# A change to a kernel

A Trainium2 kernel in raw Bass. Each change is traced through the code before it is run; then its result is given, and at the end why.

## The inputs

From the reference program:

~~~python
D_MODEL = 1024
BATCH = 1
SEQ = 512
DEPTH = 2
D_MIX = 1024
MLA_HEADS = 8
QK_NOPE = 64
QK_ROPE = 32
QK_HEAD = QK_NOPE + QK_ROPE
V_HEAD = 64
Q_LORA = 384
KV_LORA = 256
MLA_WIDTH = MLA_HEADS * V_HEAD
ROPE_THETA = 10000.0
Q_BLOCK = 128
POOL_WINDOWS = (2, 4, 8, 16)
POOL_GROUPS = len(POOL_WINDOWS)
POOL_WIDTH = D_MIX - MLA_WIDTH
POOL_GROUP_DIM = POOL_WIDTH // POOL_GROUPS
D_IN = Q_LORA + KV_LORA + QK_ROPE + POOL_WIDTH
D_FF = 2816
EPS = 1e-6
kernel_name = "hybrid_mla_pool_macaron_encoder"
_drawn_inputs = setup_inputs
def setup_inputs(seed: int = 0) -> dict:
    key = jax.random.key(seed)
    ks = jax.random.split(key, 20)
    f32 = jnp.float32
    def w(k, shape, fan_in):
        return jax.random.normal(k, shape, f32) * (fan_in ** -0.5)
    def gain(k, shape):
        return 1.0 + 0.02 * jax.random.normal(k, shape, f32)
    return {
        "x": jax.random.normal(ks[0], (BATCH, SEQ, D_MODEL), f32),
        "ffn1_norm": gain(ks[1], (DEPTH, D_MODEL)),
        "ffn1_w_gu": w(ks[2], (DEPTH, D_MODEL, 2 * D_FF), D_MODEL),
        "ffn1_w_down": w(ks[3], (DEPTH, D_FF, D_MODEL), D_FF),
        "mix_norm": gain(ks[4], (DEPTH, D_MODEL)),
        "w_in": w(ks[5], (DEPTH, D_MODEL, D_IN), D_MODEL),
        "q_lat_norm": gain(ks[6], (DEPTH, Q_LORA)),
        "kv_lat_norm": gain(ks[7], (DEPTH, KV_LORA)),
        "w_uq": w(ks[8], (DEPTH, Q_LORA, MLA_HEADS * QK_HEAD), Q_LORA),
        "w_uk": w(ks[9], (DEPTH, KV_LORA, MLA_HEADS * QK_NOPE), KV_LORA),
        "w_uv": w(ks[10], (DEPTH, KV_LORA, MLA_HEADS * V_HEAD), KV_LORA),
        "q_norm": gain(ks[11], (DEPTH, QK_HEAD)),
        "k_norm": gain(ks[12], (DEPTH, QK_HEAD)),
        "w_pool": w(ks[13], (DEPTH, POOL_GROUPS, POOL_GROUP_DIM, POOL_GROUP_DIM), POOL_GROUP_DIM),
        "pool_scale": gain(ks[14], (DEPTH, POOL_WIDTH)),
        "w_out": w(ks[15], (DEPTH, D_MIX, D_MODEL), D_MIX),
        "ffn2_norm": gain(ks[16], (DEPTH, D_MODEL)),
        "ffn2_w_gu": w(ks[17], (DEPTH, D_MODEL, 2 * D_FF), D_MODEL),
        "ffn2_w_down": w(ks[18], (DEPTH, D_FF, D_MODEL), D_FF),
    }
def setup_inputs(seed=0):
    import zlib
    import numpy as np
    out = dict(_drawn_inputs(seed))
    spreads = {}
    factors = {'ffn1_norm': 4.879,
     'mix_norm': 3.926,
     'q_lat_norm': 8.0,
     'kv_lat_norm': 8.0,
     'q_norm': 8.0,
     'k_norm': 8.0,
     'pool_scale': 4.023,
     'ffn2_norm': 6.246}
    for name, (base, spread) in spreads.items():
        noise = np.random.default_rng([zlib.crc32(name.encode()), seed]).standard_normal(out[name].shape)
        drawn = base * np.exp(spread * noise) if base else spread * noise
        out[name] = __import__('jax').numpy.asarray(drawn.astype(out[name].dtype))
    for name, factor in factors.items():
        out[name] = (out[name] * factor).astype(out[name].dtype)
    return out
~~~

## The kernel

This version passes the check below. Parts that the changes do not touch are left out, as marked.

~~~python
from contextlib import ExitStack
import concourse.bass as bass
from concourse import mybir
F32 = mybir.dt.float32
F32R = mybir.dt.float32r
ACT = mybir.ActivationFunctionType
ALU = mybir.AluOpType
AX_X = mybir.AxisListType.X
P = 128
EPS = 1e-6
QK_NOPE, QK_ROPE, V_HEAD = 64, 32, 64
QK = QK_NOPE + QK_ROPE
PAD = 8
RING = 2
BANKS = 4
def build_trunk(nc, x_in, ffn1_norm, ffn1_w_gu, ffn1_w_down, mix_norm, w_in, q_lat_norm, kv_lat_norm,
                w_uq, w_uk, w_uv, q_norm, k_norm, w_pool, pool_scale, w_out,
                ffn2_norm, ffn2_w_gu, ffn2_w_down, rope_cos, rope_sin, pool_edge, y_out):
    _, S, D = x_in.shape
    DEPTH = ffn1_w_gu.shape[0]
    F = ffn1_w_down.shape[1]
    QL, KVL = w_uq.shape[1], w_uk.shape[1]
    HEADS = w_uq.shape[2] // QK
    PG = w_pool.shape[1]
    DT, TT, FT = D // P, S // P, F // P
    QT, KT = QL // P, KVL // P
    CAT = HEADS * V_HEAD // P
    O_KV, O_PE, O_POOL = QL, QL + KVL, QL + KVL + QK_ROPE
# ... lines 29 to 32 left out
    FFN_PAIRS = FT + len(CHUNKS) * DT // 2
    MIX_PAIRS, OUT_PAIRS = 8, DT // 2
    MIX_GROUPS = 10 + 4 + 4 + 6 + 4
    PAIR_MIX = FFN_PAIRS
# ... lines 37 to 39 left out
    GROUP_MIX = 2 * FFN_PAIRS
    GROUP_UK = GROUP_MIX + 10
    GROUP_UV, GROUP_UQ, GROUP_POOL = GROUP_UK + 4, GROUP_UK + 8, GROUP_UK + 14
    GROUP_OUT = GROUP_MIX + MIX_GROUPS
    GROUP_FFN2 = GROUP_OUT + 2 * DT
    GROUPS = GROUP_FFN2 + 2 * FFN_PAIRS
    ACT_GROUPS = GROUP_POOL - GROUP_UK
    DVE_GROUPS = GROUPS - ACT_GROUPS
    assert PAIRS % RING == 0 and PAIR_MIX % RING == 0 and PAIR_FFN2 % RING == 0
    assert GROUPS % BANKS == 0 and GROUP_MIX % BANKS == 0 and GROUP_FFN2 % BANKS == 0 and GROUP_OUT % BANKS == 0
    NORMS = 5
    N_FFN1, N_MIX, N_KVL, N_QL, N_FFN2 = range(NORMS)
    V_FFN1, V_MIX, V_FFN2 = 0, DT, 2 * DT
    V_KVL = 3 * DT
    V_QL = V_KVL + KT
    V_PS = V_QL + QT
    V_QN, V_KN, V_QPE, V_KPE = V_PS + PG, V_PS + PG + 1, V_PS + PG + 2, V_PS + PG + 3
    VECS = V_KPE + 1
# ... lines 58 to 61 left out
    with ExitStack() as ctx:
        TB = 4 * S
# ... lines 64 to 67 left out
        def place(name, shape, dt, at=None):
            size = 4
            for n in shape[1:]:
                size *= n
            if at is None:
                at = used[0]
                used[0] += (size + 31) // 32 * 32
                assert used[0] <= arena_bytes, name
            return nc.alloc_sbuf_tensor_at(name, shape, dt, offset=base + at), at
        w_raw = [place(f"w_raw{b}", [P, 2048], F32)[0] for b in range(RING)]
        w_hi = [place(f"w_hi{b}", [P, 2048], F32R)[0] for b in range(RING)]
        w_lo = [place(f"w_lo{b}", [P, 2048], F32R)[0] for b in range(RING)]
# ... lines 80 to 92 stand in the diff
        gate = [place(f"gate{i}", [P, S], F32, at_q + i * TB)[0] for i in range(2)]
        up = [place(f"up{i}", [P, S], F32, at_q + (2 + i) * TB)[0] for i in range(2)]
        silu = [place(f"silu{i}", [P, S], F32, at_q + (4 + i) * TB)[0] for i in range(2)]
        hid = [place(f"hid{i}", [P, S], F32, at_q + (6 + i) * TB)[0] for i in range(2)]
        PW = S + 2 * PAD
        zp, _ = place("zp", [P, PG, PW], F32, at_q)
        win_a, _ = place("win_a", [P, PW], F32, at_q + 4 * 4 * PW)
        win_b, _ = place("win_b", [P, PW], F32, at_q + 5 * 4 * PW)
        win_s, _ = place("win_s", [P, PW], F32, at_q + 6 * 4 * PW)
        assert 7 * 4 * PW <= HEADS * TB
        x_tok, _ = place("x_tok", [P, TT, D], F32, at_k)
        y_tok, _ = place("y_tok", [P, TT, D], F32, at_k)
        prob, at_a = place("prob", [P, 2, TT, S], F32)
        z, _ = place("z", [P, QT + KT, S], F32, at_a)
        q_pe, _ = place("q_pe", [P, 2, S], F32, at_a)
        rot_a, _ = place("rot_a", [P, S], F32, at_a + 2 * TB)
        rot_b, _ = place("rot_b", [P, S], F32, at_a + 3 * TB)
        k_pe, _ = place("k_pe", [P, S], F32, at_a + 5 * TB)
        sumsq_l = [place(f"sumsq_l{i}", [P, S], F32, at_a + (6 + i) * TB)[0] for i in range(2)]
        cos_t, _ = place("cos_t", [P, S], F32)
        sin_t, _ = place("sin_t", [P, S], F32)
        k_rot, _ = place("k_rot", [P, S], F32)
        rstd_x, _ = place("rstd_x", [P, S], F32)
        rstd_l, _ = place("rstd_l", [P, S], F32)
        sumsq_x, _ = place("sumsq_x", [P, S], F32)
        square, _ = place("square", [P, S], F32)
        ones, _ = place("ones", [P, P], F32)
        ident, _ = place("ident", [P, P], F32)
        gain_rows, _ = place("gain_rows", [P, P], F32)
        gains, _ = place("gains", [P, P], F32)
        gains_qk, _ = place("gains_qk", [P, DEPTH], F32)
        edge, _ = place("edge", [P, PG, 2 * PAD], F32)
        eps_t, _ = place("eps_t", [P, 2], F32)
        k_rstd, _ = place("k_rstd", [P, HEADS * TT], F32)
        q_rstd, _ = place("q_rstd", [P, HEADS * TT], F32)
        row_max, _ = place("row_max", [P, 2, TT], F32)
        neg_max, _ = place("neg_max", [P, 2, TT], F32)
        row_sum, _ = place("row_sum", [P, 2, TT], F32)
        row_inv, _ = place("row_inv", [P, 2, TT], F32)
        psum = ctx.enter_context(nc.psum_tensor("psum", [P, 8, S], F32))
        bank = [psum[:, i, :] for i in range(8)]
        SUMS, SPREAD, TRANS, OUT = 4, 5, 4, 7
        def sem(name):
            return ctx.enter_context(nc.semaphore(name))
# ... lines 137 to 140 left out
        raw_loaded = [sem(f"raw_loaded{b}") for b in range(RING)]
        hi_split, lo_split = sem("hi_split"), sem("lo_split")
        acc_done, evac_done, evac_act = sem("acc_done"), sem("evac_done"), sem("evac_act")
        x_done, xg_hi_done, xg_lo_done = sem("x_done"), sem("xg_hi_done"), sem("xg_lo_done")
        pool_step = sem("pool_step")
        sumsq_done, sums_done, rms_done, rstd_done = sem("sumsq_done"), sem("sums_done"), sem("rms_done"), sem("rstd_done")
        silu_done, hid_done, h_hi_done, h_lo_done = sem("silu_done"), sem("hid_done"), sem("h_hi_done"), sem("h_lo_done")
# ... lines 148 to 156 stand in the diff
        inv_done, prob_done, prob_dve, trans_done = sem("inv_done"), sem("prob_done"), sem("prob_dve"), sem("trans_done")
        pt_hi_done, pt_lo_done, pt_used = sem("pt_hi_done"), sem("pt_lo_done"), sem("pt_used")
        o_hi_done, o_lo_done = sem("o_hi_done"), sem("o_lo_done")
        C_TRANS, C_PTLO, C_PTUSED, C_OLO = 2 * TT, 3, TT, 1
        def rows(w):
            return w.rearrange("l (k p) n -> l p k n", p=P)
        def gain(l, c):
            return gains[:, bass.ds(l * VECS + c, 1)]
        def pairs_of(buf, width, blocks=8, at=0):
# ... lines 166 to 177 left out
        def wait_evac(eng, l, g, back=0):
            start, add = (g, 0) if isinstance(g, int) else g
            if GROUP_UK <= start - back < GROUP_POOL:
                eng.wait_ge(evac_act, l * ACT_GROUPS + start - back - GROUP_UK + 1)
            else:
                skipped = ACT_GROUPS if start - back >= GROUP_POOL else 0
                eng.wait_ge(evac_done, l * DVE_GROUPS + (start - back - skipped + 1 + BANKS) + add)
# ... lines 185 to 196 left out
            return out
        def wait_x(eng, l, n, d):
            if n == 0:
                eng.wait_ge(x_done, d + 1)
# ... lines 201 to 207 stand in the diff
            for t in range(TT):
                sp.dma_start(x_tok[:, t, :], x_in[0, t * P:(t + 1) * P, :]).then_inc(x_loaded, 16)
            sp.dma_start(cos_t[:, :], rope_cos).then_inc(const_loaded, 16)
            sp.dma_start(sin_t[:, :], rope_sin).then_inc(const_loaded, 16)
            sp.dma_start(edge[:, :, :].rearrange("p g n -> p (g n)"), pool_edge).then_inc(const_loaded, 16)
            def wait_free(l, p):
                sp.wait_ge(lo_split, l * PAIRS + p + 1)
            def load_columns(l, p, b, w, r0, blocks, col, width=256):
                wait_free(l, p)
                half = blocks // 2
                dst = pairs_of(w_raw[b], width, blocks)
                for k in (half, 0):
                    sp.dma_start(dst[:, k:k + half, :],
                                 rows(w)[l, :, r0 + k:r0 + k + half, col]).then_inc(raw_loaded[b], 16)
            def load_ffn(l, p0, w_gu, w_down):
                for c, n in enumerate(CHUNKS):
# ... lines 224 to 227 left out
                    with sp.Fori(0, DT // 4) as i:
                        for b in range(2):
                            load_columns(l, pc + n + 2 * i + b, b, w_down, f0 // P, n,
                                         bass.ds(512 * i + 256 * b, 256))
            with sp.Fori(0, DEPTH) as l:
# ... lines 233 to 245 stand in the diff
                    sp.dma_start(w_raw[p % RING][:, at:at + 1024].rearrange("p (k n) -> p k n", k=KT),
                                 rows(w)[l]).then_inc(raw_loaded[p % RING], 16)
                p += 1
                wait_free(l, p)
                for k in range(2):
                    sp.dma_start(w_raw[p % RING][:, 1024 * k:1024 * k + HEADS * QK],
                                 rows(w_uq)[l, :, k, :]).then_inc(raw_loaded[p % RING], 16)
# ... lines 253 to 257 left out
                for n in range(OUT_PAIRS):
                    r0, c0 = (CAT, 0)[n // 2], 512 * (n % 2)
# ... lines 260 to 266 left out
        def _(act):
# ... lines 268 to 289 left out
            def split_hi_at(l, p):
                split_hi(l, p % RING, 32 * (p // RING + 1), used_at(p - RING) if p >= RING else None, p)
            def rms(l, n, dst, width):
                act.wait_ge(sums_done, l * NORMS + n + 1)
                nc.scalar.activation(dst[:, :], bank[SUMS][:, :], ACT.Sqrt, bias=eps_t[:, 0:1],
                                     scale=1.0 / width).then_inc(rms_done, 1)
# ... lines 296 to 334 left out
                gain_x(0, 0, V_FFN1, d)
            with act.Fori(0, DEPTH) as l:
                for p in range(RING):
                    split_hi_at(l, p)
# ... lines 339 to 354 stand in the diff
                    act.wait_ge(acc_done, l * GROUPS + g + 1)
                    for dst, rows_ in parts:
# ... lines 357 to 406 stand in the diff
                        last = nc.scalar.activation(h_hi[0:QK, o + s:o + s + 1, :], src[0:QK, ix, :], ACT.Copy)
                    last.then_inc(qk_hi, 1)
                def exponent(h, s, t):
                    act.wait_ge(trans_done, l * 32 + 4 * h + 4)
                    act.wait_ge(neg_done, l * 16 + 2 * h + t // 2 + 1)
                    col = bass.ds(4 * h + t, 1)
                    nc.scalar.activation(prob[:, s, t, :], bank[t][:, :], ACT.Exp, bias=neg_max[:, s, t:t + 1],
                                         scale=q_rstd[:, col], accum_out=row_sum[:, s, t:t + 1]).then_inc(exp_done, 1)
# ... lines 415 to 421 left out
                def head_pair(hp, last):
                    for s in range(2):
# ... lines 424 to 440 left out
                        nc.scalar.activation(xg_hi[64 * s:64 * s + 64, bass.ds(CAT + hp, 1), :],
                                             bank[OUT][64 * s:64 * s + 64, :].rearrange("p (o s) -> p o s", o=1),
                                             ACT.Copy).then_inc(o_hi_done, 1)
                act.wait_ge(q_filled, l * HEADS + HEADS)
                for h in range(2):
# ... lines 446 to 451 stand in the diff
                for t in range(TT):
                    exponent(0, 0, t)
                with act.Fori(0, HEADS // 2 - 1) as hp:
                    head_pair(hp, False)
# ... lines 456 to 466 left out
        def _(pe):
# ... lines 468 to 481 left out
            def mm3(out, whi, wlo, xhi, xlo, first, last):
                nc.tensor.matmul(out, whi, xhi, start=first, stop=False)
                nc.tensor.matmul(out, whi, xlo, start=False, stop=False)
                return nc.tensor.matmul(out, wlo, xhi, start=False, stop=last)
            def wait_pair(l, p):
                pe.wait_ge(lo_split, l * PAIRS + p + 1 + RING)
            def wait_bank(l, g):
                wait_evac(pe, l, g, BANKS)
            def sums(l, n, src):
                pe.wait_ge(sumsq_done, l * NORMS + n + 1)
                if n == N_QL:
                    pe.wait_ge(rms_done, l * NORMS + n)
                nc.tensor.matmul(bank[SUMS][:, :], ones[:, :], src[:, :], start=True, stop=True).then_inc(sums_done, 1)
# ... lines 495 to 531 left out
                                            range(n), wait_h if b + j == 0 else nothing, blocks=n)
            with pe.Fori(0, DEPTH) as l:
                ffn(l, 0, 0, 0, N_FFN1, 0)
                g = GROUP_MIX
# ... lines 536 to 550 stand in the diff
                pe.wait_ge(lat_lo, l * (QT + KT) + KT)
                for r in range(4):
                    wait_bank(l, GROUP_UK + r)
                    for k in range(KT):
                        c0 = 512 * k + P * r
# ... lines 556 to 561 stand in the diff
                        c_hi, c_lo = (h[:, k, t * P:(t + 1) * P] for h in (h_hi, h_lo))
# ... lines 563 to 614 stand in the diff
                    p = PAIR_OUT + 2 * half + d // 4
                    if d % 4 == 0:
# ... lines 617 to 633 stand in the diff
                    if first:
                        wait_bank(l, GROUP_OUT + DT + t)
                    else:
                        pe.wait_ge(exp_done, l * 32 + 4 * h - 4 + t + 1)
                    mm3(bank[t][:, :], h_hi[0:QK, s, t * P:(t + 1) * P], h_lo[0:QK, s, t * P:(t + 1) * P],
                        h_hi[0:QK, 2 + s, :], h_lo[0:QK, 2 + s, :], True, True).then_inc(scores_done, 1)
# ... lines 640 to 695 left out
        def _(dve):
# ... lines 697 to 721 left out
            def split_lo(l, p, b):
                dve.wait_ge(hi_split, l * PAIRS + p + 1 + RING)
                for (src, dst), (_, hi) in zip(split_parts(p, w_raw[b], w_lo[b]), split_parts(p, w_raw[b], w_hi[b])):
                    last = V.tensor_tensor(dst, src, hi.bitcast(F32), ALU.subtract)
                last.then_inc(lo_split, 1)
            def split_lo_at(l, p):
                split_lo(l, p, p % RING)
# ... lines 729 to 733 left out
            def rstd(l, n, dst):
                dve.wait_ge(rms_done, l * NORMS + n + 1)
                V.reciprocal(dst[:, :], dst[:, :]).then_inc(rstd_done, 1)
            def wait_rstd(l, n):
                dve.wait_ge(rstd_done, l * NORMS + n + 1)
# ... lines 739 to 788 left out
            with dve.Fori(0, DEPTH) as l:
# ... lines 790 to 797 left out
                rstd(l, N_MIX, rstd_x)
                wait_rstd(l, N_MIX)
                M = GROUP_MIX
                ALL = slice(0, P)
# ... lines 802 to 835 stand in the diff
                    link(V.stream_shuffle(tmp, scaled, swap))
# ... lines 837 to 886 stand in the diff
                    dve.wait_ge(scores_done, l * 32 + 4 * h + t + n)
                    V.reduce_max(row_max[:, s, t:t + n], psum[:, t:t + n, :], AX_X).then_inc(max_done, 1)
                def negate(h, s, i):
                    dve.wait_ge(max_done, l * 24 + 3 * h + (1, 3)[i])
                    V.scalar_tensor_tensor(out=neg_max[:, s, 2 * i:2 * i + 2], in0=row_max[:, s, 2 * i:2 * i + 2], scalar=-1.0,
                                           in1=q_rstd[:, bass.ds(4 * h + 2 * i, 2)], op0=ALU.mult,
                                           op1=ALU.mult).then_inc(neg_done, 1)
# ... lines 894 to 954 left out
        def _(pool):
            G = nc.gpsimd
# ... lines 957 to 965 left out
            def sum_squares(l, tiles, total, wait, base):
                for n, t in enumerate(tiles):
                    wait(n)
                    sq = G.tensor_tensor(total[:, :] if n == 0 else square[:, :], t, t, ALU.mult)
                    if n:
                        link(l, sq, base)
                        last = G.tensor_tensor(total[:, :], total[:, :], square[:, :], ALU.add)
                        if n < len(tiles) - 1:
                            link(l, last, base)
                    else:
                        first = sq
                        link(l, first, base)
                last.then_inc(sumsq_done, 1)
# ... lines 979 to 982 left out
            B = 1 + step[0]
            assert step[0] == X_LINKS
            step[0] = 0
            with pool.Fori(0, DEPTH) as l:
# ... lines 987 to 996 stand in the diff
                        lo, hi = a + s0, b - s1
                        final = n == g
                        dst = win_s if final else (win_a, win_b)[n % 2]
                        if final and g >= 1:
                            pool.wait_ge(mixed_done, l * PG + g)
                        src0 = src[:, lo - s0:hi - s0]
                        src1 = src[:, lo + s1:hi + s1]
                        link(l, G.tensor_tensor(dst[:, lo:hi], src0, src1, ALU.add), B)
                        src, a, b = dst, lo, hi
# ... lines 1006 to 1020 stand in the diff
                    for src, o in ((q_all, 0), (k_all, 2)):
                        last = G.tensor_tensor(h_lo[0:QK, o + s:o + s + 1, :], src[0:QK, ix, :],
                                               h_hi[0:QK, o + s:o + s + 1, :].bitcast(F32), ALU.subtract)
# ... lines 1024 to 1088 left out
~~~

## The check

Each version is built for the chip and then run in the instruction-level simulator with its race detector on. The run must end, and the outputs must be finite and agree with the reference within bounds. A version can fail by a data race, a semaphore race, a deadlock, NaN or inf, wrong values, a read of memory that it has not written, or a refusal by the build. The simulator fills memory that was never written with NaN and refuses most reads of bytes that still belong to an earlier tile. The race detector takes semaphore waits and drains, with what follows from them, as order. Queue order serves between TensorE's matmuls and transposes, except in the row-tile case below; on another engine it does not order a compute instruction's write after an earlier compute instruction's read, whatever the distance. It also counts as data races, when nothing orders them, two engines on one PSUM bank and 32-partition quadrant, reads included; two matmuls from different row tiles of one tiling mode into one bank and quadrant; and two Pool instructions in which different Q7 cores both read or both write the same 16 partitions, the cores being counted from each operand's start partition. A wait on an engine's compute instruction covers its earlier compute instructions. Most reads of SBUF or PSUM bytes last written under another tensor's name are refused, padding included.

## Change 1, to the kernel above

~~~diff
--- before.py
+++ after.py
@@ -80,13 +80,17 @@
         x, _ = place("x", [P, DT, S], F32)
         xg_hi, at_xg_hi = place("xg_hi", [P, DT, S], F32R)
         xg_lo, at_xg_lo = place("xg_lo", [P, DT, S], F32R)
-        sq_k = [place(f"sq_k{i}", [P, S], F32, at_xg_hi + i * TB)[0] for i in range(2)]
-        sq_q = [place(f"sq_q{i}", [P, S], F32, at_xg_hi + (2 + i) * TB)[0] for i in range(2)]
+        sq_k = [place(f"sq_k{i}", [P, S], F32, at_xg_hi + (4 + i) * TB)[0] for i in range(4)]
         q_rope, _ = place("q_rope", [P, 2, S], F32, at_xg_lo + 2 * TB)
-        h_hi, _ = place("h_hi", [P, 8, S], F32R)
-        h_lo, _ = place("h_lo", [P, 8, S], F32R)
-        v_hi, _ = place("v_hi", [P, TT, P], F32R)
-        v_lo, _ = place("v_lo", [P, TT, P], F32R)
+        h_hi, at_h_hi = place("h_hi", [P, 8, S], F32R)
+        h_lo, at_h_lo = place("h_lo", [P, 8, S], F32R)
+        sq_q = [place(f"sq_q{i}", [P, S], F32, (at_h_hi, at_h_lo)[i // 4] + (4 + i % 4) * TB)[0] for i in range(HEADS)]
+        v_hi, at_v_hi = place("v_hi", [P, TT, P], F32R)
+        v_lo, at_v_lo = place("v_lo", [P, TT, P], F32R)
+        mix3_hi, _ = place("mix3_hi", [P, S], F32R, at_v_hi)
+        mix3_lo, _ = place("mix3_lo", [P, S], F32R, at_v_lo)
+        mix_hi = [h_hi[:, QT + KT + g, :] for g in range(PG - 1)] + [mix3_hi[:, :]]
+        mix_lo = [h_lo[:, QT + KT + g, :] for g in range(PG - 1)] + [mix3_lo[:, :]]
         q_all, at_q = place("q_all", [P, HEADS, S], F32)
         k_all, at_k = place("k_all", [P, HEADS, S], F32)
         v_all, _ = place("v_all", [P, TT, HEADS * V_HEAD], F32)
@@ -148,9 +152,9 @@
         dve_step = sem("dve_step")
         lat_scaled, lat_hi, lat_lo = sem("lat_scaled"), sem("lat_hi"), sem("lat_lo")
         windowed, mixed_done, mixed_hi, mixed_lo = sem("windowed"), sem("mixed_done"), sem("mixed_hi"), sem("mixed_lo")
-        pooled_hi, pooled_lo = sem("pooled_hi"), sem("pooled_lo")
+        pooled_hi, q_sq_rope = sem("pooled_hi"), sem("q_sq_rope")
         k_rope_done, k_filled, q_rope_done, q_filled = sem("k_rope_done"), sem("k_filled"), sem("q_rope_done"), sem("q_filled")
-        k_sq, q_sq, head_sums, root_done, factor_done = sem("k_sq"), sem("q_sq"), sem("head_sums"), sem("root_done"), sem("factor_done")
+        k_sq, k_sq_rope, q_sq, head_sums, root_done, factor_done = sem("k_sq"), sem("k_sq_rope"), sem("q_sq"), sem("head_sums"), sem("root_done"), sem("factor_done")
         k_spread, k_normed = sem("k_spread"), sem("k_normed")
         qk_hi, qk_lo, v_hi_done, v_lo_done = sem("qk_hi"), sem("qk_lo"), sem("v_hi_done"), sem("v_lo_done")
         scores_done, max_done, neg_done, exp_done = sem("scores_done"), sem("max_done"), sem("neg_done"), sem("exp_done")
@@ -201,7 +205,8 @@
             else:
                 end = (GROUP_MIX, GROUP_FFN2, GROUPS)[n - 1]
                 wait_evac(eng, l, end - DT + d)
-        pooled = [place(f"pooled{i}", [P, S], F32, at_a + (4 + 2 * i) * TB)[0] for i in range(2)]
+        M_POOL, M_PE, M_Q = KT, KT + PG, KT + PG + 1
+        Q_ORDER = (2, 0, 1)
         block = ctx.enter_context(nc.Block())
         @block.sync
         def _(sp):
@@ -233,13 +238,13 @@
                 load_ffn(l, 0, ffn1_w_gu, ffn1_w_down)
                 p = PAIR_MIX
                 load_columns(l, p, p % RING, w_in, 0, DT, slice(O_KV, O_KV + 256))
-                load_columns(l, p + 1, (p + 1) % RING, w_in, 0, DT, slice(0, 256))
-                wait_free(l, p + 2)
-                for at, col, width in ((0, 256, P), (1024, O_PE - QK_NOPE, QK)):
-                    sp.dma_start(w_raw[p % RING][:, at:at + DT * width].rearrange("p (k n) -> p k n", k=DT),
-                                 rows(w_in)[l, :, :, col:col + width]).then_inc(raw_loaded[p % RING], 16)
-                load_columns(l, p + 3, (p + 3) % RING, w_in, 0, DT, slice(O_POOL, O_POOL + 256))
-                load_columns(l, p + 4, p % RING, w_in, 0, DT, slice(O_POOL + 256, O_POOL + 512))
+                load_columns(l, p + 1, (p + 1) % RING, w_in, 0, DT, slice(O_POOL, O_POOL + 256))
+                load_columns(l, p + 2, p % RING, w_in, 0, DT, slice(O_POOL + 256, O_POOL + 512))
+                wait_free(l, p + 3)
+                for at, col, width in ((0, O_PE - QK_NOPE, QK), (1024, 256, P)):
+                    sp.dma_start(w_raw[(p + 3) % RING][:, at:at + DT * width].rearrange("p (k n) -> p k n", k=DT),
+                                 rows(w_in)[l, :, :, col:col + width]).then_inc(raw_loaded[(p + 3) % RING], 16)
+                load_columns(l, p + 4, p % RING, w_in, 0, DT, slice(0, 256))
                 p += 5
                 wait_free(l, p)
                 for at, w in ((0, w_uk), (1024, w_uv)):
@@ -339,16 +344,25 @@
                 ffn(l, 0, 0, 0, N_FFN1, 1, V_MIX, False)
                 rms(l, N_MIX, rstd_x, D)
                 split_hi_at(l, PAIR_MIX + 2)
-                def latent_hi(n, t0, width):
-                    for t in range(t0, t0 + width):
-                        act.wait_ge(lat_scaled, l * (QT + KT) + t + 1)
+                def latent_hi(n, tiles):
+                    for i, t in enumerate(tiles):
+                        act.wait_ge(lat_scaled, l * (QT + KT) + (0 if n == N_KVL else KT) + i + 1)
                         nc.scalar.activation(h_hi[:, t, :], z[:, t, :], ACT.Copy, scale=gain(l, V_KVL + t)).then_inc(lat_hi, 1)
                 rms(l, N_KVL, rstd_l, KVL)
-                latent_hi(N_KVL, 0, KT)
-                for p in (PAIR_MIX + 3, PAIR_MIX + 4):
-                    split_hi_at(l, p)
-                rms(l, N_QL, rstd_l, QL)
-                latent_hi(N_QL, KT, QT)
+                latent_hi(N_KVL, range(KT))
+                split_hi_at(l, PAIR_MIX + 3)
+                def mixed(g):
+                    act.wait_ge(mixed_done, l * PG + g + 1)
+                    nc.scalar.activation(mix_hi[g], zp[:, g, PAD:PAD + S], ACT.Copy).then_inc(mixed_hi, 1)
+                mixed(0)
+                split_hi_at(l, PAIR_MIX + 4)
+                mixed(1)
+                mixed(2)
+                act.wait_ge(k_rope_done, l + 1)
+                nc.scalar.activation(k_all[QK_NOPE:QK, :, :],
+                                     k_rot[QK_NOPE:QK, :].rearrange("p (o s) -> p o s", o=1).to_broadcast([QK_ROPE, HEADS, S]),
+                                     ACT.Copy).then_inc(k_filled, 1)
+                mixed(3)
                 for p in (PAIR_MIX + 5, PAIR_MIX + 6):
                     split_hi_at(l, p)
                 def take_group(g, *parts):
@@ -357,50 +371,49 @@
                         last = nc.scalar.activation(dst, bank[g % BANKS][rows_, :], ACT.Copy)
                     last.then_inc(evac_act, 1)
                 LOW, HIGH, ALL = slice(0, 64), slice(64, P), slice(0, P)
+                def take_keys(r):
+                    take_group(GROUP_UK + r, (k_all[0:64, 2 * r, :], LOW), (k_all[0:64, 2 * r + 1, :], HIGH))
+                def take_values(t):
+                    take_group(GROUP_UV + t, (v_all[:, t, :], ALL))
                 act.wait_ge(acc_done, l * GROUPS + GROUP_UK)
-                act.wait_ge(k_rope_done, l + 1)
-                for i in range(2):
-                    nc.scalar.activation(sq_k[i][QK_NOPE:QK, :], k_pe[QK_NOPE:QK, :], ACT.Square).then_inc(k_filled, 1)
+                for i in range(4):
+                    nc.scalar.activation(sq_k[i][QK_NOPE:QK, :], k_pe[QK_NOPE:QK, :], ACT.Square).then_inc(k_sq_rope, 1)
+                    if i % 2:
+                        take_keys(i // 2)
+                rms(l, N_QL, rstd_l, QL)
+                take_keys(2)
+                take_keys(3)
+                take_values(0)
+                latent_hi(N_QL, [KT + t for t in Q_ORDER])
+                for t in range(1, TT):
+                    take_values(t)
+                split_hi_at(l, PAIR_MIX + 7)
+                act.wait_ge(mixed_lo, l * PG + PG)
+                for r in range(2):
+                    take_group(GROUP_UQ + r, (q_pe[:, r, :], ALL))
                 for r in range(4):
-                    take_group(GROUP_UK + r, (k_all[0:64, 2 * r, :], LOW), (k_all[0:64, 2 * r + 1, :], HIGH))
-                for t in range(TT):
-                    take_group(GROUP_UV + t, (v_all[:, t, :], ALL))
-                split_hi_at(l, PAIR_MIX + 7)
-                nc.scalar.activation(k_all[QK_NOPE:QK, :, :],
-                                     k_rot[QK_NOPE:QK, :].rearrange("p (o s) -> p o s", o=1).to_broadcast([QK_ROPE, HEADS, S]),
-                                     ACT.Copy).then_inc(k_filled, 1)
-                for g in range(PG):
-                    act.wait_ge(mixed_done, l * PG + g + 1)
-                    nc.scalar.activation(xg_hi[:, CAT + g, :], zp[:, g, PAD:PAD + S], ACT.Copy).then_inc(mixed_hi, 1)
-                act.wait_ge(mixed_lo, l * PG + PG)
-                for r in range(4):
-                    take_group(GROUP_UQ + r, (q_all[0:64, 2 * r, :], LOW), (q_all[0:64, 2 * r + 1, :], HIGH))
-                for r in range(2):
-                    take_group(GROUP_UQ + 4 + r, (q_pe[:, r, :], ALL))
+                    take_group(GROUP_UQ + 2 + r, (q_all[0:64, 2 * r, :], LOW), (q_all[0:64, 2 * r + 1, :], HIGH))
                 split_hi_at(l, PAIR_MIX + 8)
                 def head_root(n, dst, eps, scale):
                     act.wait_ge(head_sums, l * 2 * HEADS + (n + 1) * HEADS)
                     nc.scalar.activation(dst[:, :], bank[SUMS][:, n * 32:n * 32 + 32], ACT.Sqrt,
                                          bias=eps_t[:, eps:eps + 1], scale=scale).then_inc(root_done, 1)
+                for g in range(PG):
+                    act.wait_ge(acc_done, l * GROUPS + GROUP_POOL + g + 1)
+                    nc.scalar.activation(xg_hi[:, CAT + g, :], bank[(GROUP_POOL + g) % BANKS][:, :], ACT.Copy,
+                                         scale=gain(l, V_PS + g)).then_inc(pooled_hi, 1)
+                split_hi_at(l, PAIR_MIX + 9)
                 head_root(0, k_rstd, 0, 1.0 / QK)
-                for g in range(PG):
-                    wait_evac(act, l, GROUP_POOL + g)
-                    nc.scalar.activation(xg_hi[:, CAT + g, :], pooled[g % 2][:, :], ACT.Copy).then_inc(pooled_hi, 1)
                 act.wait_ge(evac_act, l * ACT_GROUPS + ACT_GROUPS)
                 for h in range(HEADS):
                     j = h % 4
-                    if h >= 2:
-                        act.wait_ge(head_sums, l * 2 * HEADS + HEADS + h - 1)
-                    nc.scalar.activation(sq_q[h % 2][0:QK_NOPE, :], q_all[0:QK_NOPE, h, :], ACT.Square)
-                    nc.scalar.activation(sq_q[h % 2][QK_NOPE:QK, :], q_pe[32 * j:32 * j + 32, h // 4, :],
-                                         ACT.Square).then_inc(q_sq, 1)
-                split_hi_at(l, PAIR_MIX + 9)
+                    nc.scalar.activation(sq_q[h][QK_NOPE:QK, :], q_pe[32 * j:32 * j + 32, h // 4, :],
+                                         ACT.Square).then_inc(q_sq_rope, 1)
                 act.wait_ge(q_rope_done, 2 * l + 2)
-                for h in range(HEADS):
-                    j = h % 4
-                    nc.scalar.activation(q_all[QK_NOPE:QK, h, :], q_rope[32 * j:32 * j + 32, h // 4, :],
-                                         ACT.Copy).then_inc(q_filled, 1)
-                head_root(1, q_rstd, 1, 1.0)
+                for j in range(4):
+                    for h in (j, j + 4):
+                        nc.scalar.activation(q_all[QK_NOPE:QK, h, :], q_rope[32 * j:32 * j + 32, h // 4, :],
+                                             ACT.Copy).then_inc(q_filled, 1)
                 def split_qk(h, s):
                     ix = slice(h, h + 1) if isinstance(h, int) else bass.ds(h, 1)
                     for src, o in ((q_all, 0), (k_all, 2)):
@@ -446,6 +459,7 @@
                     act.wait_ge(k_normed, l * HEADS + h + 1)
                     split_qk(h, h)
                 split_hi_at(l, PAIR_MIX + 10)
+                head_root(1, q_rstd, 1, 1.0)
                 split_hi_at(l, PAIR_MIX + 11)
                 act.wait_ge(k_normed, l * HEADS + HEADS)
                 act.wait_ge(factor_done, 2 * l + 2)
@@ -536,15 +550,13 @@
                 for p in range(5):
                     wait_pair(l, PAIR_MIX + p)
                     for j in range(2):
-                        c0, width, at, cols = (P * j, 256, 0, P) if p != 2 else (0, (P, QK)[j], 1024 * j, (P, QK)[j])
+                        c0, width, at, cols = (P * j, 256, 0, P) if p != 3 else (0, (QK, P)[j], 1024 * j, (QK, P)[j])
                         column_tile(l, g, g % BANKS, (PAIR_MIX + p) % RING, c0, width, xg_hi, xg_lo, range(DT),
                                     wait_xg(l, 1) if g == GROUP_MIX else nothing, cols=cols, at=at)
                         if g == GROUP_MIX:
                             sums(l, N_MIX, sumsq_x)
                         if g == GROUP_MIX + 3:
                             sums(l, N_KVL, sumsq_l[0])
-                        if g == GROUP_MIX + 6:
-                            sums(l, N_QL, sumsq_l[1])
                         g += 1
                 b = (PAIR_MIX + 5) % RING
                 wait_pair(l, PAIR_MIX + 5)
@@ -556,6 +568,8 @@
                         last = mm3(bank[(GROUP_UK + r) % BANKS][:, :], w_hi[b][:, c0:c0 + P], w_lo[b][:, c0:c0 + P],
                                    h_hi[:, k, :], h_lo[:, k, :], k == 0, k == KT - 1)
                     last.then_inc(acc_done, 1)
+                    if r == 2:
+                        sums(l, N_QL, sumsq_l[1])
                 for t in range(TT):
                     wait_bank(l, GROUP_UV + t)
                     for k in range(KT):
@@ -563,52 +577,48 @@
                         wv_hi, wv_lo = (w[b][:, 1024 + 512 * k:1536 + 512 * k] for w in (w_hi, w_lo))
                         last = mm3(bank[(GROUP_UV + t) % BANKS][:, :], c_hi, c_lo, wv_hi, wv_lo, k == 0, k == KT - 1)
                     last.then_inc(acc_done, 1)
+                def head_sum(n, h):
+                    for squares in ((k_sq, k_sq_rope), (q_sq, q_sq_rope))[n]:
+                        pe.wait_ge(squares, l * HEADS + h + 1 if squares is not k_sq_rope else 4 * l + 4)
+                    sq = sq_q[h] if n else sq_k[h % 4]
+                    for t in range(TT):
+                        col = n * 32 + h * TT + t
+                        last = nc.tensor.matmul(bank[SUMS][:, col:col + 1], sq[0:QK, t * P:(t + 1) * P],
+                                                ones[0:QK, 0:1], start=True, stop=True)
+                    last.then_inc(head_sums, 1)
+                pe.wait_ge(rms_done, l * NORMS + N_QL + 1)
+                for h in range(4):
+                    head_sum(0, h)
                 b0, b1 = (PAIR_MIX + 6) % RING, (PAIR_MIX + 7) % RING
                 def uq(k, r):
-                    bb, c0 = (b0, 1024 * k) if k < 2 else (b1, 0)
-                    return [w[bb][:, c0 + P * r:c0 + P * r + P] for w in (w_hi, w_lo)]
+                    b, c0 = (b0, 1024 * k) if k < 2 else (b1, 0)
+                    c0 += (4, 5, 0, 1, 2, 3)[r] * P
+                    if k == 0:
+                        wait_bank(l, GROUP_UQ + r)
+                    last = mm3(bank[(GROUP_UQ + r) % BANKS][:, :], w_hi[b][:, c0:c0 + P], w_lo[b][:, c0:c0 + P],
+                               h_hi[:, KT + k, :], h_lo[:, KT + k, :], k == 0, k == QT - 1)
+                    if k == QT - 1:
+                        last.then_inc(acc_done, 1)
                 wait_pair(l, PAIR_MIX + 6)
                 pe.wait_ge(lat_lo, l * (QT + KT) + QT + KT)
                 for k in range(QT):
                     if k == 2:
                         wait_pair(l, PAIR_MIX + 7)
                     for r in range(4):
-                        if k == 0:
-                            wait_bank(l, GROUP_UQ + r)
-                        last = mm3(bank[(GROUP_UQ + r) % BANKS][:, :], *uq(k, r), h_hi[:, KT + k, :], h_lo[:, KT + k, :],
-                                   k == 0, k == QT - 1)
-                        if k == QT - 1:
-                            last.then_inc(acc_done, 1)
+                        uq(k, r)
                 for r in (4, 5):
-                    wait_bank(l, GROUP_UQ + r)
                     for k in range(QT):
-                        last = mm3(bank[(GROUP_UQ + r) % BANKS][:, :], *uq(k, r), h_hi[:, KT + k, :], h_lo[:, KT + k, :],
-                                   k == 0, k == QT - 1)
-                    last.then_inc(acc_done, 1)
-                def head_sum(n, h):
-                    if n == 0:
-                        pe.wait_ge(k_sq, l * HEADS + h + 1)
-                        pe.wait_ge(k_filled, 3 * l + 2)
-                    else:
-                        pe.wait_ge(q_sq, l * HEADS + h + 1)
-                    sq = (sq_k, sq_q)[n]
-                    for t in range(TT):
-                        col = n * 32 + h * TT + t
-                        last = nc.tensor.matmul(bank[SUMS][:, col:col + 1], sq[h % 2][0:QK, t * P:(t + 1) * P],
-                                                ones[0:QK, 0:1], start=True, stop=True)
-                    last.then_inc(head_sums, 1)
-                for h in range(HEADS):
-                    head_sum(0, h)
+                        uq(k, r)
                 for g in range(PG):
                     wait_bank(l, GROUP_POOL + g)
                     pe.wait_ge(mixed_lo, l * PG + g + 1)
                     c0 = 1024 + P * g
                     mm3(bank[(GROUP_POOL + g) % BANKS][:, :], w_hi[b1][:, c0:c0 + P], w_lo[b1][:, c0:c0 + P],
-                        xg_hi[:, CAT + g, :], xg_lo[:, CAT + g, :], True, True).then_inc(acc_done, 1)
-                for h in range(HEADS):
-                    head_sum(1, h)
+                        mix_hi[g], mix_lo[g], True, True).then_inc(acc_done, 1)
+                for h in range(4, HEADS):
+                    head_sum(0, h)
                 def wait_pooled(k):
-                    pe.wait_ge(pooled_lo, l * PG + k - CAT + 1)
+                    wait_evac(pe, l, GROUP_POOL + k - CAT)
                 def wait_attended(k):
                     pe.wait_ge(o_lo_done, l * HEADS + 2 * (k - CAT) + 2 + C_OLO)
                 def project(half, d, ready):
@@ -617,17 +627,23 @@
                         wait_pair(l, p)
                     column_tile(l, GROUP_OUT + DT * half + d, d % BANKS, p % RING, P * (d % 4), 512, xg_hi, xg_lo,
                                 range(CAT, DT), ready if d == 0 else nothing, blocks=4)
-                for d in range(DT):
-                    project(0, d, wait_pooled)
+                def spread(h):
                     pe.wait_ge(factor_done, 2 * l + 1)
-                    if d >= 2:
-                        pe.wait_ge(k_normed, l * HEADS + d - 1)
+                    if h >= 2:
+                        pe.wait_ge(k_normed, l * HEADS + h - 1)
                     for t in range(TT):
-                        col = d * TT + t
-                        last = nc.tensor.matmul(bank[SPREAD + d % 2][0:QK, t * P:(t + 1) * P],
+                        col = h * TT + t
+                        last = nc.tensor.matmul(bank[SPREAD + h % 2][0:QK, t * P:(t + 1) * P],
                                                 k_rstd[:, col:col + 1].to_broadcast([P, QK]), ident[:, :],
                                                 start=True, stop=True)
                     last.then_inc(k_spread, 1)
+                for d in range(DT):
+                    project(0, d, wait_pooled)
+                    for h in (2 * (d % 4), 2 * (d % 4) + 1):
+                        if d < 4:
+                            spread(h)
+                        else:
+                            head_sum(1, h)
                 def scores(h, s, t, first=False):
                     if t == 0:
                         pe.wait_ge(qk_lo, l * 8 + h + 1)
@@ -802,34 +818,25 @@
                 def scale_group(m, dst, rows_=ALL):
                     wait_group(l, M + m)
                     V.tensor_tensor(dst, bank[(M + m) % BANKS][rows_, :], rstd_x[rows_, :], ALU.mult).then_inc(evac_done, 1)
-                def latent(t0, width):
-                    for t in range(t0, t0 + width):
+                def scale_latents(tiles):
+                    for t in tiles:
                         V.tensor_tensor(z[:, t, :], z[:, t, :], rstd_l[:, :], ALU.mult).then_inc(lat_scaled, 1)
-                    for t in range(t0, t0 + width):
-                        dve.wait_ge(lat_scaled, l * (QT + KT) + t + 1)
-                        dve.wait_ge(lat_hi, l * (QT + KT) + t + 1)
+                def latents_lo(n0, tiles):
+                    for i, t in enumerate(tiles):
+                        dve.wait_ge(lat_scaled, l * (QT + KT) + n0 + i + 1)
+                        dve.wait_ge(lat_hi, l * (QT + KT) + n0 + i + 1)
                         V.scalar_tensor_tensor(out=h_lo[:, t, :], in0=z[:, t, :], scalar=gain(l, V_KVL + t),
                                                in1=h_hi[:, t, :].bitcast(F32), op0=ALU.mult, op1=ALU.subtract).then_inc(lat_lo, 1)
-                for t in range(KT):
-                    scale_group(t, z[:, t, :])
-                split_lo_at(l, PAIR_MIX + 2)
-                scale_group(2, z[:, KT, :])
-                scale_group(3, z[:, KT + 1, :])
-                rstd(l, N_KVL, rstd_l)
-                wait_rstd(l, N_KVL)
-                latent(0, KT)
-                split_lo_at(l, PAIR_MIX + 3)
-                scale_group(4, z[:, KT + 2, :])
-                scale_group(5, k_pe[QK_NOPE:QK, :], slice(QK_NOPE, QK))
-                split_lo_at(l, PAIR_MIX + 4)
-                for side in (slice(0, PAD), slice(PAD + S, PW)):
-                    V.memset(zp[:, :, side], 0.0)
-                scale_group(6, zp[:, 0, PAD:PAD + S])
-                rstd(l, N_QL, rstd_l)
-                wait_rstd(l, N_QL)
-                latent(KT, QT)
-                scale_group(7, zp[:, 1, PAD:PAD + S])
-                split_lo_at(l, PAIR_MIX + 5)
+                def scale_pool(g):
+                    scale_group(M_POOL + g, zp[:, g, PAD:PAD + S])
+                def mix(g):
+                    dve.wait_ge(windowed, l * PG + g + 1)
+                    V.scalar_tensor_tensor(out=zp[:, g, PAD:PAD + S], in0=win_s[:, PAD:PAD + S], scalar=0.5 ** (g + 1),
+                                           in1=zp[:, g, PAD:PAD + S], op0=ALU.mult, op1=ALU.subtract).then_inc(mixed_done, 1)
+                def mix_split(g):
+                    dve.wait_ge(mixed_done, l * PG + g + 1)
+                    dve.wait_ge(mixed_hi, l * PG + g + 1)
+                    V.tensor_tensor(mix_lo[g], zp[:, g, PAD:PAD + S], mix_hi[g].bitcast(F32), ALU.subtract).then_inc(mixed_lo, 1)
                 def rope(dst, src, g, scaled, tmp, rows_):
                     link(V.tensor_scalar(scaled, src, g, None, ALU.mult))
                     V.tensor_tensor(dst, scaled, cos_t[rows_, :], ALU.mult)
@@ -837,50 +844,71 @@
                     link(V.tensor_tensor(tmp, tmp, sin_t[rows_, :], ALU.mult))
                     return V.tensor_tensor(dst, dst, tmp, ALU.add)
                 R = slice(QK_NOPE, QK)
+                for t in range(KT):
+                    scale_group(t, z[:, t, :])
+                split_lo_at(l, PAIR_MIX + 2)
+                for side in (slice(0, PAD), slice(PAD + S, PW)):
+                    V.memset(zp[:, :, side], 0.0)
+                scale_pool(0)
+                scale_pool(1)
+                rstd(l, N_KVL, rstd_l)
+                wait_rstd(l, N_KVL)
+                scale_latents(range(KT))
+                latents_lo(0, range(KT))
+                split_lo_at(l, PAIR_MIX + 3)
+                scale_pool(2)
+                mix(0)
+                scale_pool(3)
+                mix_split(0)
+                split_lo_at(l, PAIR_MIX + 4)
+                mix(1)
+                scale_group(M_PE, k_pe[R, :], R)
+                dve.wait_ge(evac_done, l * DVE_GROUPS + GROUP_MIX + M_PE + 1 + BANKS)
+                rope(k_rot[R, :], k_pe[R, :], gains[R, bass.ds(l * VECS + V_KPE, 1)], k_all[R, 0, :], k_all[R, 1, :], R).then_inc(k_rope_done, 1)
+                mix_split(1)
+                mix(2)
+                scale_group(M_Q, z[:, KT + Q_ORDER[0], :])
+                mix_split(2)
+                mix(3)
+                scale_group(M_Q + 1, z[:, KT + Q_ORDER[1], :])
+                mix_split(3)
+                split_lo_at(l, PAIR_MIX + 5)
+                scale_group(M_Q + 2, z[:, KT + Q_ORDER[2], :])
+                split_lo_at(l, PAIR_MIX + 6)
+                rstd(l, N_QL, rstd_l)
+                wait_rstd(l, N_QL)
+                scale_latents([KT + t for t in Q_ORDER])
+                latents_lo(KT, [KT + t for t in Q_ORDER])
+                split_lo_at(l, PAIR_MIX + 7)
                 dve.wait_ge(lat_lo, l * (QT + KT) + QT + KT)
-                rope(k_rot[R, :], k_pe[R, :], gains[R, bass.ds(l * VECS + V_KPE, 1)], rot_a[R, :], rot_b[R, :], R).then_inc(k_rope_done, 1)
-                scale_group(8, zp[:, 2, PAD:PAD + S])
-                scale_group(9, zp[:, 3, PAD:PAD + S])
-                split_lo_at(l, PAIR_MIX + 6)
-                dve.wait_ge(evac_done, l * DVE_GROUPS + GROUP_UK + BANKS)
-                for g in range(PG):
-                    dve.wait_ge(windowed, l * PG + g + 1)
-                    V.scalar_tensor_tensor(out=zp[:, g, PAD:PAD + S], in0=win_s[:, PAD:PAD + S], scalar=0.5 ** (g + 1),
-                                           in1=zp[:, g, PAD:PAD + S], op0=ALU.mult, op1=ALU.subtract).then_inc(mixed_done, 1)
-                    if g == 0:
-                        split_lo_at(l, PAIR_MIX + 7)
-                for g in range(PG):
-                    dve.wait_ge(mixed_done, l * PG + g + 1)
-                    dve.wait_ge(mixed_hi, l * PG + g + 1)
-                    V.tensor_tensor(xg_lo[:, CAT + g, :], zp[:, g, PAD:PAD + S], xg_hi[:, CAT + g, :].bitcast(F32),
-                                    ALU.subtract).then_inc(mixed_lo, 1)
-                split_lo_at(l, PAIR_MIX + 8)
-                dve.wait_ge(evac_act, l * ACT_GROUPS + ACT_GROUPS)
                 for r in range(2):
+                    wait_evac(dve, l, GROUP_UQ + r)
                     rope(q_rope[:, r, :], q_pe[:, r, :], gain(l, V_QPE), rot_a[:, :], rot_b[:, :], ALL).then_inc(q_rope_done, 1)
                     dve.wait_ge(q_rope_done, 2 * l + r + 1)
+                split_lo_at(l, PAIR_MIX + 8)
                 def head_factor(n, dst):
                     dve.wait_ge(root_done, 2 * l + n + 1)
                     V.reciprocal(dst[:, :], dst[:, :]).then_inc(factor_done, 1)
-                head_factor(0, k_rstd)
                 for g in range(PG):
                     wait_group(l, GROUP_POOL + g)
-                    V.tensor_scalar(pooled[g % 2][:, :], bank[(GROUP_POOL + g) % BANKS][:, :], gain(l, V_PS + g), None,
-                                    ALU.mult).then_inc(evac_done, 1)
-                    wait_evac(dve, l, GROUP_POOL + g)
                     dve.wait_ge(pooled_hi, l * PG + g + 1)
-                    V.tensor_tensor(xg_lo[:, CAT + g, :], pooled[g % 2][:, :], xg_hi[:, CAT + g, :].bitcast(F32),
-                                    ALU.subtract).then_inc(pooled_lo, 1)
-                split_lo_at(l, PAIR_MIX + 9)
-                dve.wait_ge(k_filled, 3 * l + 3)
+                    V.scalar_tensor_tensor(out=xg_lo[:, CAT + g, :], in0=bank[(GROUP_POOL + g) % BANKS][:, :],
+                                           scalar=gain(l, V_PS + g), in1=xg_hi[:, CAT + g, :].bitcast(F32),
+                                           op0=ALU.mult, op1=ALU.subtract).then_inc(evac_done, 1)
+                head_factor(0, k_rstd)
+                dve.wait_ge(k_filled, l + 1)
                 for d in range(DT):
                     add_to_x(l, GROUP_OUT + d, d % BANKS, d, 1.0)
-                    dve.wait_ge(k_spread, l * HEADS + d + 1)
-                    V.scalar_tensor_tensor(out=k_all[0:QK, d, :], in0=k_all[0:QK, d, :], scalar=gains_qk[0:QK, bass.ds(l, 1)],
-                                           in1=bank[SPREAD + d % 2][0:QK, :], op0=ALU.mult, op1=ALU.mult).then_inc(k_normed, 1)
-                    if d == 1:
-                        head_factor(1, q_rstd)
-                split_lo_at(l, PAIR_MIX + 10)
+                    if d < 4:
+                        for h in (2 * d, 2 * d + 1):
+                            dve.wait_ge(k_spread, l * HEADS + h + 1)
+                            V.scalar_tensor_tensor(out=k_all[0:QK, h, :], in0=k_all[0:QK, h, :], scalar=gains_qk[0:QK, bass.ds(l, 1)],
+                                                   in1=bank[SPREAD + h % 2][0:QK, :], op0=ALU.mult, op1=ALU.mult).then_inc(k_normed, 1)
+                    if d == 0:
+                        split_lo_at(l, PAIR_MIX + 9)
+                    if d == 4:
+                        split_lo_at(l, PAIR_MIX + 10)
+                head_factor(1, q_rstd)
                 split_lo_at(l, PAIR_MIX + 11)
                 dve.wait_ge(factor_done, 2 * l + 2)
                 def maximum(h, s, t, n=1):
@@ -987,10 +1015,8 @@
                 x_squares(l, 1, B)
                 sum_squares(l, [z[:, t, :] for t in range(KT)], sumsq_l[0],
                             lambda t: wait_evac(pool, l, GROUP_MIX + t), B)
-                sum_squares(l, [z[:, KT + t, :] for t in range(QT)], sumsq_l[1],
-                            lambda t: wait_evac(pool, l, GROUP_MIX + KT + t), B)
                 for g in range(PG):
-                    wait_evac(pool, l, GROUP_MIX + 6 + g)
+                    wait_evac(pool, l, GROUP_MIX + M_POOL + g)
                     src, a, b = zp[:, g, :], 0, PW
                     for n in range(g + 1):
                         s0, s1 = (1, 0) if n == 0 else (2 ** (n - 1), 2 ** (n - 1))
@@ -1006,15 +1032,21 @@
                     G.tensor_tensor(win_s[:, PAD:2 * PAD], win_s[:, PAD:2 * PAD], edge[:, g, 0:PAD], ALU.mult)
                     G.tensor_tensor(win_s[:, S:S + PAD], win_s[:, S:S + PAD], edge[:, g, PAD:2 * PAD],
                                     ALU.mult).then_inc(windowed, 1)
+                sum_squares(l, [z[:, KT + t, :] for t in Q_ORDER], sumsq_l[1],
+                            lambda t: wait_evac(pool, l, GROUP_MIX + M_Q + t), B)
                 for h in range(HEADS):
                     if h % 2 == 0:
                         wait_evac(pool, l, GROUP_UK + h // 2)
-                    if h == 0:
-                        pool.wait_ge(k_filled, 3 * l + 2)
-                    if h >= 2:
-                        pool.wait_ge(head_sums, l * 2 * HEADS + h - 1)
-                    G.tensor_tensor(sq_k[h % 2][0:QK_NOPE, :], k_all[0:QK_NOPE, h, :], k_all[0:QK_NOPE, h, :],
+                    if h >= 4:
+                        pool.wait_ge(head_sums, l * 2 * HEADS + h - 3)
+                    G.tensor_tensor(sq_k[h % 4][0:QK_NOPE, :], k_all[0:QK_NOPE, h, :], k_all[0:QK_NOPE, h, :],
                                     ALU.mult).then_inc(k_sq, 1)
+                pool.wait_ge(acc_done, l * GROUPS + GROUP_OUT)
+                for h in range(HEADS):
+                    if h % 2 == 0:
+                        wait_evac(pool, l, GROUP_UQ + 2 + h // 2)
+                    G.tensor_tensor(sq_q[h][0:QK_NOPE, :], q_all[0:QK_NOPE, h, :], q_all[0:QK_NOPE, h, :],
+                                    ALU.mult).then_inc(q_sq, 1)
                 def split_qk(h, s, dyn):
                     ix = bass.ds(h, 1) if dyn else slice(h, h + 1)
                     pool.wait_ge(qk_hi, l * 8 + h + 1)
~~~

### Trace

1. Hunks in order.
 - Placement: `sq_k` becomes four tiles at `at_xg_hi + (4 + i) * TB`. `sq_q` becomes eight tiles over blocks 4..7 of `h_hi` and `h_lo`. `mix3_hi/lo` lie over `v_hi/v_lo`. `mix_hi/mix_lo` name blocks 5..7 of `h_hi/h_lo` plus mix3.
 - Semaphores: `pooled_lo` goes; `q_sq_rope` and `k_sq_rope` come. `pooled` tiles go; `M_POOL, M_PE, M_Q, Q_ORDER` come.
 - SP: order of the `w_in` pairs is now KV, pool, pool, (PE, q block 2), q 0..1.
 - ACT: mixed copies go into `mix_hi`, pooled copies come straight from PSUM into `xg_hi`, and `head_root(1)` is later.
 - PE: the N_QL sums run inside UK, head sums 0..3 precede UQ, pool matmuls read `mix_hi/mix_lo`, head sums 4..7 follow them, and spreads and query sums sit inside `project`.
 - DVE: reordered, with pooled low parts from PSUM.
 - Pool: windows precede the q squares; it takes over the query nope squares.

2. Numbers: S=512, TB=2048 bytes, DT=8, CAT=8*64/128=4, KT=2, QT=3, PG=4. UK begins at MIX+10, UV at UK+4, UQ at UK+8, POOL at UK+14, OUT at UK+18. M_POOL=2, M_PE=6, M_Q=7.

3. SP and PE pair order. Pair 3 holds QK-wide columns at 0 (8*96=768 elements, below 1024) and the 128-wide block at 1024. PE uses `if p != 3 else (0, (QK, P)[j], 1024 * j, (QK, P)[j])`, which matches. Group 6 is k_pe, 7 is q tile 2, and 8 and 9 are tiles 0 and 1, as `Q_ORDER = (2, 0, 1)` says. DVE scales groups 0,1,2,3,4,5,6,7,8,9 in that order, so the `evac_done` counts hold.

4. Could the N_QL sums inside UK deadlock? PE issues UK 0..2 and then waits for `sumsq_done`. Pool needs q tiles evacuated and its windows finished. Window g waits `mixed_done` g, which DVE gives in `mix(0..3)`, each before the scales that follow. ACT supplies `mixed_hi` before its UK work. UK+0..2 wait only on the evacuation of MIX+6..8, which DVE does. ACT then takes keys 2, 3 after `rms(N_QL)`, and UK+3's bank wait needs MIX+9. The chain moves.

5. Bank SUMS. `sums(N_QL)` waits `rms_done` of N_KVL, and the first key head sum waits `rms_done` N_QL + 1. The square-root read is therefore finished before columns are overwritten.

6. `mix_hi` and `sq_q` over `h_hi/h_lo`. Latents use blocks 0..4 and mixes 5..7. `sq_q[0]` covers block 4, latent KT+2. ACT writes its rope rows after `evac_act` reaches ACT_GROUPS, so UQ matmuls are done with that block. `sq_q[1..3]` cover mixes 0..2; ACT has by then passed `acc_done` for POOL+3. Pool waits `acc_done, l * GROUPS + GROUP_OUT`, the same point. `split_qk` touches blocks 0..3 only. These reuses are ordered.

7. `q_pe` over z blocks 0 and 1: ACT first waits `mixed_lo` = 4, and DVE issues those splits after `latents_lo(0, ...)`. `rot_a/rot_b` over z 2 and 3 follow the DVE wait on `lat_lo`. `q_all` over `zp` and the windows also follows `mixed_lo`. All closed.

8. `sq_k` over `xg_hi`. Tile i starts at byte (4+i)*2048 of `xg_hi`, which is exactly `xg_hi[:, CAT + i, :]`. The first writes come after `act.wait_ge(acc_done, l * GROUPS + GROUP_UK)`, so the mix matmuls have finished reading normed x. The entry is safe. What about the exit?

9. Tile 0 serves heads 0 and 4. Pool writes head 4 after `head_sums` >= 1 (h-3=1). PE order is head_sum(0,0..3), UQ, pool matmuls g=0..3, then `for h in range(4, HEADS): head_sum(0, h)`. So PE still reads `sq_k[0..3][0:QK]` after all four pool matmuls are issued.

10. ACT, meanwhile: `act.wait_ge(acc_done, l * GROUPS + GROUP_POOL + g + 1)` followed by the activation into `xg_hi[:, CAT + g, :]`. For g=0, l=0 this passes as soon as the first pool matmul group completes. The write covers the bytes of `sq_k[0]`, on all 128 partitions. PE has not yet read them for head 4, since matmuls g=1..3 stand in front.

11. Is there another wait on ACT that implies `head_sums` 5..8? The preceding ACT instructions are UQ takes (waiting `acc_done` of UQ) and `split_hi_at(PAIR_MIX + 8)`. The body of `used_at` is left out, but pair MIX+6 was last used by UQ, earlier in PE order than head 4. `head_root(0, ...)`, the one wait on `head_sums` = 8, now stands after the pooled loop; before the change it stood in front of it. `acc_done` is not incremented by head sums, and a wait on a PE instruction covers only earlier ones.

12. From the other side: does PE's head_sum(0,4) have to finish before pool matmul 0? It is queued behind it, so the order is reversed. Do its own waits, `k_sq` and `k_sq_rope`, help? They order it after Pool and after the early ACT squares, not against the pooled copy. Pool's head-4 write into `sq_k[0]` is likewise unordered with the pooled copy. So ACT write and PE read of one region are unordered, for all four tiles.

13. On likely timing it is worse: three pool groups of three matmuls separate the ACT trigger from the read, so the pooled copy probably lands first and the read would meet bytes named `xg_hi`. That is a consequence of the same missing order.

14. Remaining places. DVE's pooled low part reads the bank after `pooled_hi`, so ACT and DVE do not meet in it; its in0 is PSUM and in1 SBUF, which the Trainium skill's PSUM page allows (one PSUM tensor input). The k rope scratch in `k_all[R, 0..1]` precedes ACT's `k_filled`, which waits `k_rope_done`. Spread heads 2d, 2d+1 alternate two banks and wait `k_normed` h-1. `head_root(1)` follows all eight query sums.

15. Weighing: one fault, certain on every schedule as a missing order: the pooled copy into `xg_hi[:, CAT + g, :]` against the key head sums 4..7 that use `sq_k[g]`, with Pool's squares joining it. The forecast is a data race on SBUF; a refused read under another name is the second possibility from the same cause.

Verdict before the run: it fails with a data race (chance of passing: 4 in 100).

### Result

The version failed with a data race.

~~~text
RaceCondition: Single-core race (core 0)
WRITE(xg_hi_56) without proper synchronization with prior op WRITE(sq_k0_58) which is Pool instruction #68, but this WRITE is only synchronized with Pool instructions through #67.
Prior Instruction I-8677 :  PL TensorTensor wait:S[head_sums]>=R[Pool_tmp_8674] out=[dt.float32@sq_k0_58_set:[[512, 64], [1, 512]]] in=[dt.float32@k_all_78_set+2048:[[4096, 64], [1, 512]], dt.float32@k_all_78_set+2048:[[4096, 64], [1, 512]]] op=AluOpType.mult  update:S[k_sq]++1
Current Instruction I-1604 : ACT Activation out=[dt.float32r@xg_hi_56_set+2048:[[4096, 128], [1, 512]]] in=[dt.float32@psum_set:[[4096, 128], [1, 512]], 0, dt.float32@gains_112_set:R[Activation_tmp_1602][[128, 128], [1, 1]], 0] func=ActivationFunctionType.Copy  update:S[pooled_hi]++1
~~~

## Trying a fix

Steps 9 to 12 found this. `WRITE(xg_hi_56)` is the pooled copy for g=0, at byte offset 2048; `WRITE(sq_k0_58)`, Pool instruction #68, is head 4's square, one past the synchronized #67. All eight key head sums must precede the copies, as `head_root(0, ...)` ensured before the change.

~~~diff
--- before.py
+++ after.py
@@ -399,4 +399,5 @@
                     nc.scalar.activation(dst[:, :], bank[SUMS][:, n * 32:n * 32 + 32], ACT.Sqrt,
                                          bias=eps_t[:, eps:eps + 1], scale=scale).then_inc(root_done, 1)
+                head_root(0, k_rstd, 0, 1.0 / QK)
                 for g in range(PG):
                     act.wait_ge(acc_done, l * GROUPS + GROUP_POOL + g + 1)
@@ -404,5 +405,4 @@
                                          scale=gain(l, V_PS + g)).then_inc(pooled_hi, 1)
                 split_hi_at(l, PAIR_MIX + 9)
-                head_root(0, k_rstd, 0, 1.0 / QK)
                 act.wait_ge(evac_act, l * ACT_GROUPS + ACT_GROUPS)
                 for h in range(HEADS):
~~~

The wait for `head_sums` at `l * 2 * HEADS + HEADS` covers PE's reads of all four tiles, and through `k_sq` and `k_sq_rope` the Pool and ACT writes. No cycle appears: PE's pool matmuls need only `evac_act` of UQ+2 to UQ+5, and head sums 4 to 7 need nothing after the moved line. No count changes. The remaining risk is another reuse of `h_hi`, `h_lo` or `v_hi` whose users are left out. Chance of passing: 85 in 100.

The patched version passed the check.

The run confirms that waiting for the key sums closes the race; it was not run on a chip. The patch cures the fault, but copies 0 to 2 now wait for more key sums than they need. "All eight ... must precede the copies" asks too much: copy g needs 5 + g sums. The message's 2048 counts elements, 4 × 512, no "byte offset". The pool matmuls need more than "only `evac_act`": also `mixed_lo`.

## Why change 1 failed

Scratch bytes may be written under another name only after the scratch's last writer and reader. A wait on a PE instruction covers only PE's earlier ones, and heads 4 to 7 stand later. Before the change `sq_k` lay in blocks 0 and 1, apart from the pooled copies. The fault matters on a chip too: the Trainium skill's big-picture page calls unsynchronised concurrent access to one memory a real hazard.

The trace in hindsight. The forecast was right. Steps 8, 10, 11 and 12 decided it and hold; step 12 named the exact pair reported, "Pool's head-4 write into `sq_k[0]`". Step 4 says that UK+0..2 wait "only" on evacuations, which is false: PE also waits in front of them on `wait_pair(l, PAIR_MIX + 5)` and on `lat_lo`, though the chain still moves. Step 1 puts the spreads and query sums inside `project`; they follow its call in the loop over d. Step 11 leaned on the left-out body of `used_at`, and said so; the result settles that nothing in the left-out lines orders the reported pair. Step 13's timing, "probably lands first", is a guess that no run shows. The PE read in step 12 is not in the message's pair. The refused read in step 15 was not reached; the patched version still shares those bytes and passes, so the missing order was the fault and the sharing itself is allowed.

To carry over. When scratch tiles are laid over blocks of a live buffer, or a wait on their last reader is moved later, check that each new write to those blocks still waits for the scratch's last writer and reader, not only for an earlier instruction on the reader's queue.
